# A change to a kernel

A Trainium2 kernel in Tile. Each change is traced through the code before it is run; then its result is given, and at the end why.

## The inputs

From the reference program:

~~~python
D_MODEL = 1024
BATCH = 1
SEQ = 512
DEPTH = 2
CHUNK = 64
Q_BLOCK = 128
HEAD_DIM = 128
N_MIX_HEADS = D_MODEL // HEAD_DIM
MIX_WIDTH = N_MIX_HEADS * HEAD_DIM
A_HEADS = N_MIX_HEADS // 2
B_HEADS = N_MIX_HEADS - A_HEADS
C_HEADS = N_MIX_HEADS // 2
D_HEADS = N_MIX_HEADS - C_HEADS
A_HALF = HEAD_DIM // 2
A_W = A_HEADS * HEAD_DIM
B_W = B_HEADS * HEAD_DIM
C_W = C_HEADS * HEAD_DIM
D_W = D_HEADS * HEAD_DIM
CONV_W = 4
ROPE_THETA = 10000.0
RMS_EPS = 1e-6
PLE_DIM = 256
N_GROUPS = 4
EXPERTS_PER_GROUP = 4
N_EXPERTS = N_GROUPS * EXPERTS_PER_GROUP
TOP_K_IN_GROUP = 2
EXPERT_FF = D_MODEL // 2
EVEN_SPLITS = (A_W, A_W, A_W, B_W, B_W, B_W, B_W, B_HEADS, B_HEADS)
ODD_SPLITS = (C_W, C_W, C_W, C_W, C_HEADS, C_HEADS, D_W, D_W, D_W, D_HEADS)
EVEN_IN = sum(EVEN_SPLITS)
ODD_IN = sum(ODD_SPLITS)
kernel_name = 'hybrid_chunk_causal_trunk'
_first_inputs = setup_inputs
_narrow_inputs = setup_inputs
~~~

The reference program's inputs, by name, type and shape:

~~~text
x: float32 [1, 512, 1024]
p: float32 [2, 1, 512, 256]
norm_mix: float32 [2, 1024]
norm_ffn: float32 [2, 1024]
norm_final: float32 [1024]
ab_w_in: float32 [1, 1024, 3592]
ab_w_out: float32 [1, 1024, 1024]
a_lam_q1: float32 [1, 64]
a_lam_k1: float32 [1, 64]
a_lam_q2: float32 [1, 64]
a_lam_k2: float32 [1, 64]
a_subln: float32 [1, 128]
b_conv: float32 [1, 4, 1024]
b_igate_bias: float32 [1, 4]
b_fgate_bias: float32 [1, 4]
b_norm: float32 [1, 128]
cd_w_in: float32 [1, 1024, 3596]
cd_w_out: float32 [1, 1024, 1024]
c_conv: float32 [1, 4, 1536]
c_a_log: float32 [1, 4]
c_dt_bias: float32 [1, 4]
c_norm: float32 [1, 128]
d_fgate_bias: float32 [1, 4]
moe_w_group: float32 [2, 1024, 4]
moe_b_group: float32 [2, 4]
moe_w_router: float32 [2, 1024, 16]
moe_b_router: float32 [2, 16]
moe_w_gate: float32 [2, 16, 1024, 512]
moe_w_up: float32 [2, 16, 1024, 512]
moe_w_down: float32 [2, 16, 512, 1024]
ple_w_gate: float32 [2, 1024, 1024]
ple_w_proj: float32 [2, 256, 1024]
~~~

## The kernel

This version passes the check below. Parts that the changes do not touch are left out, as marked.

~~~python
import math
from contextlib import ExitStack
import concourse.bass as bass
import concourse.tile as tile
from concourse import mybir
from concourse._compat import with_exitstack
F32 = mybir.dt.float32
F32R = mybir.dt.float32r
BF = mybir.dt.bfloat16
I32 = mybir.dt.int32
AF = mybir.ActivationFunctionType
OP = mybir.AluOpType
AX = mybir.AxisListType
S = 512
DM = 1024
T = 4
KD = 8
NH = 4
HD = 128
NE = 16
FF = 512
EPS = 1e-6
NEG = -1e30
NBLK = 23
C_ID, C_IOTA, C_I16, C_E128, C_ONE, C_PIDX, C_GLOB = 0, 128, 256, 272, 288, 289, 296
C_MT, C_CH, C_LT, C_SEL, C_LOAD = 296, 424, 552, 680, 896
C_MN, C_COS, C_SIN, C_EVEN = 1192, 1704, 2216, 1536
C_BAND, C_RST, C_MP, C_MS, C_MA, C_ODD, C_END = 2728, 3624, 4136, 4264, 4392, 1792, 4520
P_SUB, P_BN, P_CN, P_CB, P_CC, P_GE, P_GO, P_RB, P_END = 0, 1, 2, 3, 35, 83, 86, 89, 91
def _layer_units(layer):
    outs = lambda g: [("out", g, nh, hp) for nh in range(2) for hp in range(2)]
    if layer == 0:
        u = [("T", 2, k) for k in range(4)] + [("gates", 0)]
        for n in range(NH):
            u += [("F", 0, n), ("F", 1, n)]
        u += [("T", 5, k) for k in range(4)] + [("T", 6, k) for k in range(4)]
        for n in range(NH):
            u += [("F", 3, n), ("F", 4, n)]
            if n == 0:
                u += outs(0)
    else:
        u = [("T", 8, k) for k in range(4)] + [("gates", 1)]
        for n in range(NH):
            u += [("F", 0, n), ("F", 1, n), ("F", 2, n), ("F", 3, n)]
        for n in range(NH):
            u += [("F", 6, n), ("F", 7, n)]
            if n == 0:
                u += outs(0)
    u += outs(1)
    if len(u) % 2:
        u += [("pad",)]
    u += [("router", layer), ("p", layer), ("pp", 0), ("pp", 1)]
    for e in range(NE + 1):
        u += [(m, e, k) if e < NE else ("pad",) for m in ("gate", "up") for k in range(4)]
        u += [("down", e - 1, k) if e else ("pad",) for k in range(4)]
    for nh in range(2):
        u += [("pg", nh, k) for k in range(4)]
    return u
UNITS = _layer_units(0) + _layer_units(1)
FIRST = [UNITS.index(("router", l)) // 2 + 2 for l in range(2)]
@with_exitstack
def tile_hybrid_trunk(ctx, tc, x, wst, gains, small, lam, cst, out, stop=None):
    nc = tc.nc
    const = ctx.enter_context(tc.tile_pool(name="const", bufs=1))
    st = ctx.enter_context(tc.tile_pool(name="st", bufs=2))
    psm = ctx.enter_context(tc.tile_pool(name="psm", bufs=4, space=bass.MemoryType.PSUM))
    psw = ctx.enter_context(tc.tile_pool(name="psw", bufs=4, space=bass.MemoryType.PSUM))
    dram = ctx.enter_context(tc.tile_pool(name="dram", bufs=1, space=bass.MemoryType.DRAM))
    mm = nc.tensor.matmul
# ... lines 70 to 72 left out
    tt = nc.vector.tensor_tensor
    nc.scalar.preload_act_table_set("natural_log_exp_and_others")
    h = const.tile([128, T, DM], F32, name="h")
    for t in range(T):
        nc.sync.dma_start(out=h[:, t, :], in_=x[t * 128:(t + 1) * 128, :])
    sm = const.tile([128, P_END], F32, name="sm")
    nc.gpsimd.dma_start(out=sm, in_=small)
    cs = const.tile([128, C_GLOB], F32, name="cs")
    nc.gpsimd.dma_start(out=cs, in_=cst[:, :C_GLOB])
    ident = cs[:, C_ID:C_ID + 128]
    iota = cs[:, C_IOTA:C_IOTA + 128]
    epsc = const.tile([128, 1], F32, name="epsc")
    nc.vector.memset(epsc, EPS)
    onesm = const.tile([128, 128], F32, name="onesm")
    nc.vector.memset(onesm, 1.0)
    onesb = const.tile([128, 128], BF, name="onesb")
    nc.vector.memset(onesb, 1.0)
    identb = const.tile([128, 128], BF, name="identb")
    nc.vector.tensor_copy(identb, ident)
    maskc = const.tile([128, 128], BF, name="maskc")
    maskq = const.tile([128, 128], BF, name="maskq")
    ltri = const.tile([128, 128], BF, name="ltri")
    sel = const.tile([36, NH, 128], F32R, name="sel")
    with tc.tile_pool(name="cload", bufs=1) as cl:
        c2 = cl.tile([128, C_LOAD], F32, name="c2")
# ... lines 98 to 104 left out
        raw = None
        pools = None
    def weights(cx, raw, split):
        W.pools = (cx.enter_context(tc.tile_pool(name="rawp", bufs=raw)),
                   cx.enter_context(tc.tile_pool(name="wp", bufs=split)))
    def unit(kind, a=None):
        while UNITS[W.pos][0] == "pad":
            W.pos += 1
        assert UNITS[W.pos][0] == kind, (UNITS[W.pos], kind)
        c, half = divmod(W.pos, 2)
        if half == 0 or W.raw is None:
            W.raw = W.pools[0].tile([128, 2, 1024], F32, name="raw")
            nc.sync.dma_start(out=W.raw, in_=wst[c])
        src = W.raw[:, half, :]
        hi = W.pools[1].tile([128, 1024], F32R, name="whi")
        nc.scalar.copy(hi, src)
        lo = W.pools[1].tile([128, 1024], F32R, name="wlo")
        nc.vector.tensor_sub(lo, src, hi.bitcast(F32))
        W.pos += 1
        if a:
            return (hi.rearrange("p (a b) -> p a b", a=a), lo.rearrange("p (a b) -> p a b", a=a))
        return hi, lo
    def mm3(ps, l, r, start, stop):
        mm(ps, l[0], r[0], start=start, stop=False)
        mm(ps, l[0], r[1], start=False, stop=False)
        mm(ps, l[1], r[0], start=False, stop=stop)
    def norm_tile(pool, t, gbc):
        sq = pool.tile([128, DM], F32, name="nsq")
        ss = st.tile([128, 2], F32, name="nss", bufs=4)
        act(sq, h[:, t, :], AF.Square, accum_out=ss[:, 0:1])
        act(ss[:, 1:2], ss[:, 0:1], AF.Ln, bias=epsc, scale=1.0 / DM)
        act(ss[:, 0:1], ss[:, 1:2], AF.Exp, scale=-0.5)
        xn = pool.tile([128, DM], F32, name="xn")
        stt(xn, h[:, t, :], ss[:, 0:1], gbc, op0=OP.mult, op1=OP.mult)
        return xn
    def to_T(src, t, xt):
        for half in range(2):
            ps = psw.tile([128, 4, 128], F32, name="w")
            for d in range(4):
                k = 4 * half + d
                nc.tensor.transpose(ps[:, d, :], src[:, k * 128:(k + 1) * 128], ident)
            o = (slice(None), slice(4 * half, 4 * half + 4), slice(t * 128, (t + 1) * 128))
            nc.scalar.copy(xt[0][o], ps)
            nc.vector.tensor_sub(xt[1][o], ps, xt[0][o].bitcast(F32))
    def gain_bc(pool, i):
        g = pool.tile([128, DM], F32, name="gbc", bufs=1)
        nc.scalar.dma_start(out=g, in_=gains[i:i + 1, :].to_broadcast([128, DM]))
        return g
    def proj_f(xt, w):
        ps = psm.tile([128, S], F32, name="m")
        for k in range(KD):
            mm3(ps, (w[0][:, k, :], w[1][:, k, :]), (xt[0][:, k, :], xt[1][:, k, :]), k == 0, k == KD - 1)
        return ps
    def proj_t(xt, emit):
        w = [unit("T", 2) for _ in range(4)]
        for t in range(T):
            ps = psm.tile([128, 512], F32, name="m")
            c = slice(t * 128, (t + 1) * 128)
            for k in range(KD):
                wk = w[k // 2]
                mm3(ps, (xt[0][:, k, c], xt[1][:, k, c]), (wk[0][:, k % 2, :], wk[1][:, k % 2, :]), k == 0, k == 7)
            emit(t, ps)
    def values(xt, pool):
        v = [pool.tile([128, T, HD + 1], F32, name="v", bufs=6) for _ in range(NH)]
        for n in range(NH):
            nc.gpsimd.memset(v[n][:, :, HD:], 1.0)
        def emit(t, ps):
            for n in range(NH):
                nc.scalar.copy(v[n][:, t, :HD], ps[:, n * 128:(n + 1) * 128])
        proj_t(xt, emit)
        return v
    def conv_silu(tmp, ps, wcol, o, scale=1.0):
        acc = tmp()
        act(acc, ps, AF.Copy, scale=sm[:, wcol + 3:wcol + 4])
        for j in range(1, 4):
            stt(acc[:, j:], ps[:, :S - j], sm[:, wcol + 3 - j:wcol + 4 - j], acc[:, j:], op0=OP.mult, op1=OP.add)
        e = tmp()
        nc.gpsimd.tensor_scalar(e, acc, -80.0, None, op0=OP.max)
        act(e, e, AF.Exp, scale=-1.0)
        act(e, e, AF.Ln, bias=1.0)
        act(e, e, AF.Exp, scale=-1.0)
        stt(o, acc, scale, e, op0=OP.mult, op1=OP.mult)
    def rows_split(r, rows):
        nc.vector.memset(r.bitcast(F32), 0.0)
        nc.scalar.copy(r[0:4, :], rows)
        nc.vector.tensor_sub(r[32:36, :], rows, r[0:4, :].bitcast(F32))
    def bcast(rows, n, which=None):
        ps = psw.tile([128, S], F32, name="w")
        mm(ps, (sel if which is None else which)[:, n, :], rows, start=True, stop=True)
        return ps
    def log_sigmoid_rows(r4, ps, r0, bias):
        f, a = r4(), r4()
        ts(f, ps[r0:r0 + 4, :], bias, None, op0=OP.add)
        ts(a, f, -1.0, None, op0=OP.mult)
        tt(a, a, f, op=OP.max)
        act(a, a, AF.Exp, scale=-1.0)
        act(a, a, AF.Ln, bias=1.0)
        stt(f, f, 0.0, a, op0=OP.min, op1=OP.subtract)
        return f, a
    def cols_of(c, rows):
        ps = psw.tile([128, T, NH], F32, name="w")
        for t in range(T):
            nc.tensor.transpose(ps[:, t, :], rows[:, t * 128:(t + 1) * 128], ident[:4, :4])
        nc.vector.tensor_copy(c, ps)
    def mean_ln(tmp, src, scale):
        sq = tmp()
        act(sq, src, AF.Square)
        ps = psw.tile([128, S], F32, name="w")
        mm(ps, onesm, sq, start=True, stop=True)
        l = tmp()
        act(l, ps, AF.Ln, bias=epsc, scale=scale)
        return l
    def out_proj(mix):
        w = [unit("out", 2) for _ in range(4)]
        for t in range(T):
            c = slice(t * 128, (t + 1) * 128)
            for nh in range(2):
                ps = psm.tile([128, 512], F32, name="m")
                for j in range(4):
                    m, wk = mix[j], w[2 * nh + j // 2]
                    mm3(ps, (m[0][:, c], m[1][:, c]), (wk[0][:, j % 2, :], wk[1][:, j % 2, :]), j == 0, j == 3)
                r = slice(nh * 512, (nh + 1) * 512)
                tt(h[:, t, r], h[:, t, r], ps, op=OP.add)
    def softmax_block(p, ps, n):
        nm = st.tile([128, 4], F32, name="nm", bufs=6)
        nc.vector.reduce_max(nm[:, 0:1], ps[:, :n], axis=AX.X)
        ts(nm[:, 1:2], nm[:, 0:1], -1.0, None, op0=OP.mult)
        act(p[:, :n], ps[:, :n], AF.Exp, bias=nm[:, 1:2], accum_out=nm[:, 2:3])
        nc.vector.reciprocal(nm[:, 3:4], nm[:, 2:3])
        return p, nm[:, 3:4]
    def put_T(wt, p, i):
        ps = psw.tile([128, 4, 128], F32, name="w")
        for j in range(i + 1):
            nc.tensor.transpose(ps[:, j, :], p[:, j * 128:(j + 1) * 128], ident)
        nc.scalar.copy(wt[:, :i + 1, i * 128:(i + 1) * 128], ps[:, :i + 1, :])
    def pv(v, wt):
        o = psw.tile([128, S], F32, name="w")
        for j in range(T):
            mm(o[:, j * 128:], v[:, j, :HD], wt[:, j, j * 128:], start=(j == 0), stop=(j == T - 1))
        return o
    def norm_T(pool, gi):
        xt = (pool.tile([128, KD, S], F32R, name="xth"), pool.tile([128, KD, S], F32R, name="xtl"))
        with tc.tile_pool(name="np", bufs=2) as np_:
            g = gain_bc(np_, gi)
            for t in range(T):
                to_T(norm_tile(np_, t, g), t, xt)
        return xt
    def finish(pool, src):
        hi = pool.tile([128, S], F32R, name="mixh", bufs=5)
        lo = pool.tile([128, S], F32R, name="mixl", bufs=5)
        nc.scalar.copy(hi, src)
        nc.vector.tensor_sub(lo, src, hi.bitcast(F32))
        return hi, lo
    def even_mixer():
        with ExitStack() as cx:
            xp = cx.enter_context(tc.tile_pool(name="xp", bufs=1))
            weights(cx, 3, 5)
            xt = norm_T(xp, 0)
            mp = cx.enter_context(tc.tile_pool(name="mp", bufs=2))
            tmp = lambda: mp.tile([128, S], F32, name="tmp", bufs=8)
            ce = mp.tile([128, C_EVEN], F32, name="ce", bufs=1)
# ... lines 266 to 269 left out
            acol = mp.tile([128, T, NH], F32, name="acol", bufs=1)
            ecol = mp.tile([128, T, NH], F32, name="ecol", bufs=1)
            mrs = mp.tile([36, S], F32R, name="mrs", bufs=1)
            lmb = st.tile([128, 4], F32, name="lmb", bufs=1)
            sgain = st.tile([128, 1], F32, name="sgain", bufs=1)
            nlam = lmb[:, 2:3]
            lm = mp.tile([128, 4, 64], F32, name="lm", bufs=1)
            nc.gpsimd.dma_start(out=lm, in_=lam[None].to_broadcast([128, 4, 64]))
            lmt = mp.tile([128, 2, 64], F32, name="lmt", bufs=1)
# ... lines 279 to 285 left out
            va = values(xt, mp)
            gps = proj_f(xt, unit("gates", 8))
            r4 = lambda: tmp()[0:4, :]
            lf, ar = log_sigmoid_rows(r4, gps, 32, sm[32:36, P_GE:P_GE + 1])
            fc = r4()
# ... lines 291 to 303 left out
            for n in range(NH):
                qk = mp.tile([128, 2, S], F32, name="qk")
# ... lines 306 to 308 left out
                sw = mp.tile([128, 2, S], F32, name="sw", bufs=1)
# ... lines 310 to 314 left out
                wt = mp.tile([128, 4, S], F32, name="wt", bufs=1)
                for i in range(T):
                    nk = 128 * (i + 1)
                    pr = []
                    for m in range(2):
                        ps = psw.tile([128, S], F32, name="w")
# ... lines 321 to 324 left out
                    c1 = st.tile([128, 1], F32, name="c1", bufs=4)
# ... lines 326 to 332 left out
                stt(l, o, sgain, l, op0=OP.mult, op1=OP.mult)
                mix.append(finish(mp, l))
            vb = values(xt, mp)
            og = mp.tile([128, T, 512], F32, name="og", bufs=1)
            proj_t(xt, lambda t, ps: ts(og[:, t, :], ps, -80.0, None, op0=OP.max))
            act(og, og, AF.Exp, scale=-1.0)
            act(og, og, AF.Ln, bias=1.0)
            act(og, og, AF.Exp, scale=-1.0)
            mixb = []
            for n in range(NH):
                qk = mp.tile([128, 2, S], F32, name="qk")
                q, k = qk[:, 0, :], qk[:, 1, :]
                conv_silu(tmp, proj_f(xt, unit("F", 8)), P_CB + 4 * n, q)
                conv_silu(tmp, proj_f(xt, unit("F", 8)), P_CB + 4 * (NH + n), k, HD ** -0.5)
                if n == 0:
                    out_proj(mix)
                mb = bcast(mrs, n)
                at = mp.tile([128, 4, S], F32, name="wt", bufs=1)
                for j in range(T):
# ... lines 352 to 354 left out
                    ps = psw.tile([128, S], F32, name="w")
                    mm(ps[:, c], k[:, j * 128:(j + 1) * 128], q[:, c], start=True, stop=True)
                    tt(at[:, j, c], at[:, j, c], ps[:, c], op=OP.mult)
                nd = [psw.tile([128, 2, HD + 1], F32, name="w") for _ in range(2)]
# ... lines 359 to 362 left out
                dn = st.tile([128, 2, T], F32, name="dn")
# ... lines 364 to 379 left out
                ps = psw.tile([128, T, 128], F32, name="w")
                for t in range(T):
                    nc.tensor.transpose(ps[:, t, :], o3[:, t, :], ident)
                ps = ps.rearrange("p t d -> p (t d)")
                hi = mp.tile([128, S], F32R, name="mixh", bufs=5)
                lo = mp.tile([128, S], F32R, name="mixl", bufs=5)
                bn = sm[:, P_BN:P_BN + 1]
                act(hi, ps, AF.Copy, scale=bn)
                stt(lo, ps, bn, hi.bitcast(F32), op0=OP.mult, op1=OP.subtract)
                mixb.append((hi, lo))
            out_proj(mixb)
    def odd_mixer():
        with ExitStack() as cx:
            xp = cx.enter_context(tc.tile_pool(name="xp", bufs=1))
            weights(cx, 2, 5)
            xt = norm_T(xp, 2)
            mp = cx.enter_context(tc.tile_pool(name="mp", bufs=2))
            tmp = lambda: mp.tile([128, S], F32, name="tmp", bufs=16)
            co = mp.tile([128, C_ODD], F32, name="co", bufs=1)
            nc.gpsimd.dma_start(out=co, in_=cst[:, C_BAND:C_BAND + C_ODD])
            band = lambda i: co[:, 128 * i:128 * i + 128][:, None, :].to_broadcast([128, T, 128])
            rst = co[0:4, C_RST - C_BAND:C_RST - C_BAND + S]
            mpos = co[:, C_MP - C_BAND:C_MP - C_BAND + 128]
            mstr = co[:, C_MS - C_BAND:C_MS - C_BAND + 128]
            idb = ident[:, None, :].to_broadcast([128, T, 128])
            q3 = lambda a: a.rearrange("p (c i) -> p c i", c=T)
            blk = lambda a, c: a[:, c * 128:(c + 1) * 128]
            bcol = mp.tile([128, T, NH], F32, name="bcol", bufs=1)
            betc = mp.tile([128, T, NH], F32, name="betc", bufs=1)
            ktc = mp.tile([128, T, NH], F32, name="ktc", bufs=1)
            brs = mp.tile([36, S], F32R, name="brs", bufs=1)
            crs = mp.tile([36, S], F32R, name="crs", bufs=1)
            vd = values(xt, mp)
            gps = proj_f(xt, unit("gates", 8))
            r4 = lambda: tmp()[0:4, :]
            one4 = cs[0:4, C_ONE:C_ONE + 1].to_broadcast([4, S])
            ea = st.tile([4, 1], F32, name="ea", bufs=1)
            act(ea, sm[0:4, P_GO + 1:P_GO + 2], AF.Exp)
# ... lines 418 to 421 left out
            act(sa, sa, AF.Exp, scale=-1.0)
            act(sa, sa, AF.Ln, bias=1.0)
            stt(sp, sp, 0.0, sa, op0=OP.max, op1=OP.add)
            ts(sp, sp, ea, -1.0, op0=OP.mult, op1=OP.mult)
            nc.vector.tensor_tensor_scan(sa, rst, sp, 0.0, op0=OP.mult, op1=OP.add)
            cols_of(bcol, sa)
            rows_split(brs, sa)
            be = r4()
            ts(be, gps[32:36, :], -80.0, None, op0=OP.max)
# ... lines 431 to 436 left out
            lf, fc = log_sigmoid_rows(r4, gps, 64, sm[64:68, P_GO:P_GO + 1])
            nc.vector.tensor_tensor_scan(fc, one4, lf, 0.0, op0=OP.mult, op1=OP.subtract)
            rows_split(crs, fc)
            mix = []
            for n in range(NH):
                q, k, v = tmp(), tmp(), tmp()
                conv_silu(tmp, proj_f(xt, unit("F", 8)), P_CC + 4 * n, q)
                conv_silu(tmp, proj_f(xt, unit("F", 8)), P_CC + 4 * (NH + n), k)
                conv_silu(tmp, proj_f(xt, unit("F", 8)), P_CC + 4 * (2 * NH + n), v)
                gc = tmp()
# ... lines 447 to 452 left out
                dc = st.tile([128, 2, T], F32, name="dc")
# ... lines 454 to 465 left out
                ps = psw.tile([128, T, 128], F32, name="w")
                for c in range(T):
                    nc.tensor.transpose(ps[:, c, :], blk(k, c), ident)
                kt, kd = tmp(), tmp()
                tt(q3(kt), ps, col(ktc[:, :, n]), op=OP.mult)
                tt(q3(kd), ps, col(dc[:, 1, :]), op=OP.mult)
                ps = psw.tile([128, T, 128], F32, name="w")
                for c in range(T):
                    nc.tensor.transpose(ps[:, c, :], blk(v, c), ident)
                vt = tmp()
                tt(q3(vt), ps, col(betc[:, :, n]), op=OP.mult)
                ps = psw.tile([128, T, 128], F32, name="w")
                for c in range(T):
                    mm(ps[:, c, :], blk(k, c), blk(k, c), start=True, stop=True)
                for c in range(T):
                    stt(blk(gn, c), ps[:, c, :], betc[:, c, n:n + 1], blk(gn, c), op0=OP.mult, op1=OP.mult)
                ps = psw.tile([128, T, 128], F32, name="w")
# ... lines 483 to 485 left out
                ps = psw.tile([128, T, 128], F32, name="w")
# ... lines 487 to 492 left out
                ps = psw.tile([128, T, 128], F32, name="w")
# ... lines 494 to 496 left out
                for i in range(1, 7):
                    ps = psw.tile([128, T, 128], F32, name="w")
# ... lines 499 to 501 left out
                    if i < 6:
                        ps = psw.tile([128, T, 128], F32, name="w")
# ... lines 504 to 506 left out
                    ps = psw.tile([128, T, 128], F32, name="w")
                    for c in range(T):
                        mm(ps[:, c, :], blk(xs, c), blk(tv, c), start=True, stop=True)
                    tt(q3(tv), q3(tv), ps, op=OP.add)
                u, w = tmp(), tmp()
                ps = psw.tile([128, T, 128], F32, name="w")
                for c in range(T):
                    mm(ps[:, c, :], blk(kt, c), blk(tv, c), start=True, stop=True)
                nc.scalar.copy(q3(w), ps)
                ps = psw.tile([128, T, 128], F32, name="w")
                for c in range(T):
                    mm(ps[:, c, :], blk(tv, c), blk(vt, c), start=True, stop=True)
                nc.scalar.copy(q3(u), ps)
                o = psw.tile([128, T, 128], F32, name="w")
                sn = None
                for c in range(T):
                    if c:
                        ps = psw.tile([128, 128], F32, name="w")
# ... lines 525 to 528 left out
                    if c < T - 1:
                        ps = psw.tile([128, 128], F32, name="w")
                        mm(ps, blk(kd, c), blk(u, c), start=True, stop=True)
                        s2 = mp.tile([128, 128], F32, name="state")
# ... lines 533 to 547 left out
                mix.append(finish(mp, e))
            mixd = []
            for n in range(NH):
                q, k = tmp(), tmp()
                act(q, proj_f(xt, unit("F", 8)), AF.Copy, scale=HD ** -0.5)
                nc.scalar.copy(k, proj_f(xt, unit("F", 8)))
                if n == 0:
                    out_proj(mix)
                wt = mp.tile([128, 4, S], F32, name="wt", bufs=1)
                for i in range(T):
                    nk = 128 * (i + 1)
                    ps = psw.tile([128, S], F32, name="w")
# ... lines 560 to 564 left out
                    put_T(wt, p, i)
                o = pv(vd[n], wt)
                mixd.append(finish(mp, o))
            out_proj(mixd)
    yrow = dram.tile([NBLK * 128, DM], F32, name="yrow")
    xrow = dram.tile([S, DM], F32, name="xrow")
    def moe(cx, layer):
        kp_ = cx.enter_context(tc.tile_pool(name="kp", bufs=1))
        cw = kp_.tile([128, 2, T], F32, name="cw")
        rowf = kp_.tile([128, 2, T], F32, name="rowf")
        rowi = kp_.tile([128, 2, T], I32, name="rowi")
        exi = kp_.tile([1, 8], I32, name="exi")
        exf = kp_.tile([1, 8], F32, name="exf")
        tokf = kp_.tile([128, NBLK], F32, name="tokf")
        toki = kp_.tile([128, NBLK], I32, name="toki")
        pj = kp_.tile([128, T, DM], F32, name="pj")
        weights(cx, 5, 8)
        with tc.tile_pool(name="ro", bufs=1) as rp:
            xt = (rp.tile([128, KD, S], F32R, name="xth"), rp.tile([128, KD, S], F32R, name="xtl"))
            with tc.tile_pool(name="np", bufs=2) as np_:
# ... lines 585 to 590 left out
            ps = psm.tile([128, S], F32, name="m")
# ... lines 592 to 595 left out
            rl = rp.tile([20, S], F32, name="rl")
            ts(rl, ps[:20, :], sm[:20, P_RB + layer:P_RB + layer + 1], None, op0=OP.add)
            lp = psw.tile([128, T, 20], F32, name="w")
            for t in range(T):
                nc.tensor.transpose(lp[:, t, :], rl[:, t * 128:(t + 1) * 128], ident[:20, :20])
            lg = rp.tile([128, T, 20], F32, name="lg")
# ... lines 602 to 604 left out
            def first_max(v, w, ii, name):
                m = rp.tile([128, T], F32, name=name + "m")
                nc.vector.reduce_max(m, v, axis=AX.X)
                b = lambda a: a[:, :, None].to_broadcast([128, T, w])
                o = rp.tile([128, T, w], F32, name=name + "o")
                tt(o, v, b(m), op=OP.is_equal)
                tt(o, o, ii, op=OP.mult)
                f = rp.tile([128, T], F32, name=name + "f")
                nc.vector.tensor_reduce(f, o, axis=AX.X, op=OP.min)
                tt(o, ii, b(f), op=OP.is_equal)
                return m, o
            gm, go = first_max(lg[:, :, 0:4], 4, i4, "g")
            b4 = lambda a: a[:, :, None].to_broadcast([128, T, 4])
            pen = rp.tile([128, T, 4], F32, name="pen")
            ts(pen, go, -NEG, NEG, op0=OP.mult, op1=OP.add)
            ev = rp.tile([128, T, NE], F32, name="ev")
# ... lines 621 to 623 left out
            ev2 = rp.tile([128, T, NE], F32, name="ev2")
            stt(ev2, o1, 3 * NEG, ev, op0=OP.mult, op1=OP.add)
            m2, o2 = first_max(ev2, NE, i16, "b")
            ob = rp.tile([128, T, NE], BF, name="ob")
            tt(ob, o1, o2, op=OP.add)
            pp = psw.tile([128, T + 1, NE], F32, name="w")
# ... lines 630 to 635 left out
            pos = rp.tile([128, T + 1, NE], F32, name="pos")
            nc.vector.tensor_copy(pos, pp)
            ext = rp.tile([128, 2, NE], F32, name="ext")
# ... lines 639 to 645 left out
            rb = rp.tile([128, NE], F32, name="rb")
# ... lines 647 to 650 left out
            rw = rp.tile([128, 2, T, NE], F32, name="rw")
# ... lines 652 to 659 left out
            slot = rp.tile([128, 2, T], F32, name="slot")
            blkn = rp.tile([128, 2, T], F32, name="blkn")
            om = rp.tile([128, 2, T, NE], F32, name="om")
# ... lines 663 to 670 left out
            wh = rp.tile([128, 2 * T, 128], BF, name="wh")
            wb = rp.tile([128, 2 * T, 2, NBLK], BF, name="wb")
            eqb = rp.tile([128, 2 * T, NBLK], F32, name="eqb")
# ... lines 674 to 676 left out
            tp = psw.tile([128, NBLK], F32, name="w")
# ... lines 678 to 685 left out
            pt = rp.tile([128, T, 4], F32, name="pt")
            tt(pt, lg[:, :, 0:4], b4(gm), op=OP.subtract)
            act(pt, pt, AF.Exp)
            ptop = rp.tile([128, T], F32, name="ptop")
            nc.vector.reduce_sum(ptop, pt, axis=AX.X)
            nc.vector.reciprocal(ptop, ptop)
            ee = rp.tile([128, T], F32, name="ee")
            tt(ee, m2, m1, op=OP.subtract)
            act(ee, ee, AF.Exp)
            er = rp.tile([128, T], F32, name="er")
# ... lines 696 to 699 left out
            xe = rp.tile([1, 8, NE], F32, name="xe")
# ... lines 701 to 707 left out
            for t in range(T):
                c = slice(t * 128, (t + 1) * 128)
                for nh in range(2):
                    ps = psm.tile([128, 512], F32, name="m")
# ... lines 712 to 714 left out
        with tc.tile_pool(name="wk", bufs=2) as wk:
            def gather(idx):
                xg = wk.tile([128, DM], F32, name="xg", bufs=3)
                nc.gpsimd.indirect_dma_start(out=xg, out_offset=None, in_=xrow,
                                             in_offset=bass.IndirectOffsetOnAxis(ap=idx, axis=0))
                return xg
            def turned(xg, emit):
                for half in range(2):
                    ps = psw.tile([128, 4, 128], F32, name="w")
                    for d in range(4):
                        k = 4 * half + d
                        nc.tensor.transpose(ps[:, d, :], xg[:, k * 128:(k + 1) * 128], ident)
                    emit(slice(4 * half, 4 * half + 4), ps)
            def split_x(xg):
                eh = wk.tile([128, KD, 128], F32R, name="eh")
                el = wk.tile([128, KD, 128], F32R, name="el")
                def emit(k, ps):
                    nc.scalar.copy(eh[:, k, :], ps)
                    nc.vector.tensor_sub(el[:, k, :], ps, eh[:, k, :].bitcast(F32))
                turned(xg, emit)
                return eh, el
            def swiglu(g, u):
                s = wk.tile([128, FF], F32, name="sg")
                ts(s, g, -80.0, None, op0=OP.max)
                act(s, s, AF.Exp, scale=-1.0)
                act(s, s, AF.Ln, bias=1.0)
                act(s, s, AF.Exp, scale=-1.0)
                tt(s, s, g, op=OP.mult)
                tt(s, s, u, op=OP.mult)
                ps = psw.tile([128, 4, 128], F32, name="w")
                for f in range(4):
                    nc.tensor.transpose(ps[:, f, :], s[:, f * 128:(f + 1) * 128], ident)
                return ps
# ... lines 748 to 750 left out
            for e in range(NE + 1):
                if e < NE:
# ... lines 753 to 757 left out
                    for m in ("gate", "up"):
                        ps = psm.tile([128, FF], F32, name="m")
# ... lines 760 to 766 left out
                    hh = wk.tile([128, 4, 128], F32R, name="hh")
                    hl = wk.tile([128, 4, 128], F32R, name="hl")
# ... lines 769 to 771 left out
                if e:
                    yp = [psm.tile([128, 512], F32, name="m") for _ in range(2)]
# ... lines 774 to 778 left out
                    y = wk.tile([128, DM], F32, name="y", bufs=3)
# ... lines 780 to 784 left out
            cnt = st.tile([128, 1], F32, name="cnt", bufs=1)
            nc.vector.memset(cnt, 0.0)
            with tc.For_i(0, nx, 1) as xi:
                eq = wk.tile([128, NBLK], F32, name="eq", bufs=1)
                ef = wk.tile([128, 1], F32, name="ef", bufs=1)
                ei = wk.tile([1, 1], I32, name="ei", bufs=1)
                ti = wk.tile([128, 1], I32, name="ti", bufs=1)
# ... lines 792 to 799 left out
                for c in (0, 1, 2, 3, 10, 11):
                    r = W.pools[0].tile([128, 2, 1024], F32, name="raw")
                    nc.sync.dma_start(out=r, in_=wst[bass.ds(ex * 6 + (FIRST[layer] + c), 1)].rearrange("o p a b -> (o p) a b"))
                    wraw.append(r)
                xt_ = wk.tile([128, KD, 128], F32, name="xgt", bufs=1)
                turned(gather(ti), lambda k, ps: nc.vector.tensor_copy(xt_[:, k, :], ps))
                gu = []
                for m in range(2):
                    ps = psm.tile([128, FF], F32, name="m")
# ... lines 809 to 813 left out
                ht = wk.tile([128, 4, 128], F32, name="sg")
                nc.vector.tensor_copy(ht, ps)
                y = wk.tile([128, DM], F32, name="y", bufs=3)
                for nh in range(2):
                    ps = psm.tile([128, 512], F32, name="m")
# ... lines 819 to 825 left out
    def ple(cx, cw, rowi, pj):
        mp = cx.enter_context(tc.tile_pool(name="pl", bufs=1))
        xt = (mp.tile([128, KD, S], F32R, name="xth"), mp.tile([128, KD, S], F32R, name="xtl"))
        for t in range(T):
            for j in range(2):
                yg = mp.tile([128, DM], F32, name="yg", bufs=4)
# ... lines 832 to 836 left out
        for nh in range(2):
            w = [unit("pg", 2) for _ in range(4)]
            for t in range(T):
                ps = psm.tile([128, 512], F32, name="m")
# ... lines 841 to 844 left out
                s = mp.tile([128, 512], F32, name="sg", bufs=3)
# ... lines 846 to 852 left out
    def finish_h():
        for t in range(T):
            nc.sync.dma_start(out=out[t * 128:(t + 1) * 128, :], in_=h[:, t, :])
    for layer in range(2):
        (odd_mixer if layer else even_mixer)()
        if layer == 0:
            with tc.tile_pool(name="zp", bufs=1) as zp:
                zt = zp.tile([128, DM], F32, name="zt")
# ... lines 861 to 870 left out
    with tc.tile_pool(name="np", bufs=2) as np_:
# ... lines 872 to 874 left out
def _constants():
# ... lines 876 to 897 left out
    for i in range(7):
        b = 1 << i
        m = ((p // (2 * b)) == (f // (2 * b))) & ((p // b) % 2 == 1) & ((f // b) % 2 == 0)
        c[:, C_BAND + 128 * i:C_BAND + 128 * (i + 1)] = np.where(m, -1, 0)
    c[:, C_RST:C_RST + S] = (np.arange(S) % 128 != 0)[None, :]
    c[:, C_MP:C_MP + 128] = np.where(f < p, -1e30, 0)
    c[:, C_MS:C_MS + 128] = np.where(f < p, 0, 1e30)
    return c
def _pack(i):
# ... lines 907 to 910 left out
    for layer in range(2):
        w = f["ab_w_in"][0] if layer == 0 else f["cd_w_in"][0]
        wo = f["ab_w_out"][0] if layer == 0 else f["cd_w_out"][0]
        offs = np.concatenate([[0], np.cumsum(widths[layer])])
        kmaj = lambda a: a.reshape(a.shape[0] // 128, 128, a.shape[1]).transpose(1, 0, 2)
        for u in _layer_units(layer):
# ... lines 917 to 926 left out
            elif kind == "F":
                a = offs[u[1]] + 128 * u[2]
                o = kmaj(w[:, a:a + 128])
            elif kind == "out":
                half = u[1] if layer == 0 else u[1]
                r = half * 512 + u[3] * 256
                o = kmaj(wo[r:r + 256, u[2] * 512:(u[2] + 1) * 512])
            elif kind == "router":
                g = np.zeros((DM, 128), np.float32)
                g[:, :4] = f["moe_w_group"][layer]
# ... lines 937 to 971 left out
_NAMES = ["x", "wst", "gains", "small", "lam", "cst"]
def kernel(**inputs):
# ... lines 974 to 981 left out
    for name in _NAMES:
        a = _np.ascontiguousarray(packed[name])
        arrays[f"in_{name}_dram"] = a
        args.append(nc.dram_tensor(f"in_{name}_dram", a.shape, _mybir.dt.from_np(a.dtype), kind="ExternalInput").ap())
    args.append(nc.dram_tensor("out_0_dram", (S, DM), F32, kind="ExternalOutput").ap())
# ... lines 987 to 991 left out
~~~

## The check

Each version is built for the chip and then run in the instruction-level simulator with its race detector on. The run must end, and the outputs must be finite and agree with the reference within bounds. A version can fail by a data race, a semaphore race, a deadlock, NaN or inf, wrong values, a read of memory that it has not written, or a refusal by the build. The simulator fills memory that was never written with NaN and refuses most reads of bytes that still belong to an earlier tile. Tile gives a tile its slot at its first write; tiles of one tag take their slots in the order in which the code first writes them, while other ready work may be reordered; a deadlock over slots is found when the kernel is built. The race detector takes semaphore waits and drains, with what follows from them, as order. Queue order serves between TensorE's matmuls and transposes, except in the row-tile case below; on another engine it does not order a compute instruction's write after an earlier compute instruction's read, whatever the distance. It also counts as data races, when nothing orders them, two engines on one PSUM bank and 32-partition quadrant, reads included; two matmuls from different row tiles of one tiling mode into one bank and quadrant; and two Pool instructions in which different Q7 cores both read or both write the same 16 partitions, the cores being counted from each operand's start partition. A wait on an engine's compute instruction covers its earlier compute instructions. Most reads of SBUF or PSUM bytes last written under another tensor's name are refused, padding included.

## Change 1, to the kernel above

~~~diff
--- before.py
+++ after.py
@@ -25,10 +25,11 @@
 C_ID, C_IOTA, C_I16, C_E128, C_ONE, C_PIDX, C_GLOB = 0, 128, 256, 272, 288, 289, 296
 C_MT, C_CH, C_LT, C_SEL, C_LOAD = 296, 424, 552, 680, 896
 C_MN, C_COS, C_SIN, C_EVEN = 1192, 1704, 2216, 1536
-C_BAND, C_RST, C_MP, C_MS, C_MA, C_ODD, C_END = 2728, 3624, 4136, 4264, 4392, 1792, 4520
+C_BAND, C_MP, C_MS, C_ODD, C_END = 2728, 3624, 3752, 1152, 3880
 P_SUB, P_BN, P_CN, P_CB, P_CC, P_GE, P_GO, P_RB, P_END = 0, 1, 2, 3, 35, 83, 86, 89, 91
+ODD_ORDER = [("C", 0), ("C", 1), ("D", 0), ("C", 2), ("C", 3), ("D", 1), ("D", 2), ("D", 3)]
 def _layer_units(layer):
-    outs = lambda g: [("out", g, nh, hp) for nh in range(2) for hp in range(2)]
+    outs = lambda a, b: [("out", nh, p) for nh in range(2) for p in (a, b)]
     if layer == 0:
         u = [("T", 2, k) for k in range(4)] + [("gates", 0)]
         for n in range(NH):
@@ -36,17 +37,14 @@
         u += [("T", 5, k) for k in range(4)] + [("T", 6, k) for k in range(4)]
         for n in range(NH):
             u += [("F", 3, n), ("F", 4, n)]
-            if n == 0:
-                u += outs(0)
+        u += outs(0, 1) + outs(2, 3)
     else:
         u = [("T", 8, k) for k in range(4)] + [("gates", 1)]
-        for n in range(NH):
-            u += [("F", 0, n), ("F", 1, n), ("F", 2, n), ("F", 3, n)]
-        for n in range(NH):
-            u += [("F", 6, n), ("F", 7, n)]
-            if n == 0:
-                u += outs(0)
-    u += outs(1)
+        for kind, n in ODD_ORDER:
+            u += [("F", i, n) for i in ((0, 1, 2, 3) if kind == "C" else (6, 7))]
+            if (kind, n) == ("D", 1):
+                u += outs(0, 2)
+        u += outs(1, 3)
     if len(u) % 2:
         u += [("pad",)]
     u += [("router", layer), ("p", layer), ("pp", 0), ("pp", 1)]
@@ -164,8 +162,8 @@
                 wk = w[k // 2]
                 mm3(ps, (xt[0][:, k, c], xt[1][:, k, c]), (wk[0][:, k % 2, :], wk[1][:, k % 2, :]), k == 0, k == 7)
             emit(t, ps)
-    def values(xt, pool):
-        v = [pool.tile([128, T, HD + 1], F32, name="v", bufs=6) for _ in range(NH)]
+    def values(xt, pool, bufs):
+        v = [pool.tile([128, T, HD + 1], F32, name="v", bufs=bufs) for _ in range(NH)]
         for n in range(NH):
             nc.gpsimd.memset(v[n][:, :, HD:], 1.0)
         def emit(t, ps):
@@ -237,10 +235,17 @@
         for j in range(i + 1):
             nc.tensor.transpose(ps[:, j, :], p[:, j * 128:(j + 1) * 128], ident)
         nc.scalar.copy(wt[:, :i + 1, i * 128:(i + 1) * 128], ps[:, :i + 1, :])
+    def put_Tj(wt, p, i):
+        ps = psw.tile([128, 4, 128], F32, name="w")
+        for j in range(i + 1):
+            nc.tensor.transpose(ps[:, j, :], p[:, j * 128:(j + 1) * 128], ident)
+        for j in range(i + 1):
+            nc.scalar.copy(wt[j][:, i * 128:(i + 1) * 128], ps[:, j, :])
     def pv(v, wt):
         o = psw.tile([128, S], F32, name="w")
         for j in range(T):
-            mm(o[:, j * 128:], v[:, j, :HD], wt[:, j, j * 128:], start=(j == 0), stop=(j == T - 1))
+            w = wt[j] if isinstance(wt, list) else wt[:, j]
+            mm(o[:, j * 128:], v[:, j, :HD], w[:, j * 128:], start=(j == 0), stop=(j == T - 1))
         return o
     def norm_T(pool, gi):
         xt = (pool.tile([128, KD, S], F32R, name="xth"), pool.tile([128, KD, S], F32R, name="xtl"))
@@ -249,16 +254,16 @@
             for t in range(T):
                 to_T(norm_tile(np_, t, g), t, xt)
         return xt
-    def finish(pool, src):
-        hi = pool.tile([128, S], F32R, name="mixh", bufs=5)
-        lo = pool.tile([128, S], F32R, name="mixl", bufs=5)
+    def finish(pool, src, bufs=7):
+        hi = pool.tile([128, S], F32R, name="mixh", bufs=bufs)
+        lo = pool.tile([128, S], F32R, name="mixl", bufs=bufs)
         nc.scalar.copy(hi, src)
         nc.vector.tensor_sub(lo, src, hi.bitcast(F32))
         return hi, lo
     def even_mixer():
         with ExitStack() as cx:
             xp = cx.enter_context(tc.tile_pool(name="xp", bufs=1))
-            weights(cx, 3, 5)
+            weights(cx, 2, 5)
             xt = norm_T(xp, 0)
             mp = cx.enter_context(tc.tile_pool(name="mp", bufs=2))
             tmp = lambda: mp.tile([128, S], F32, name="tmp", bufs=8)
@@ -283,7 +288,7 @@
             stt(lmb[:, 2:3], lmb[:, 0:1], -1.0, lmb[:, 1:2], op0=OP.mult, op1=OP.add)
             ts(lmb[:, 2:3], lmb[:, 2:3], -lam_init, None, op0=OP.add)
             ts(sgain, sm[:, P_SUB:P_SUB + 1], 1.0 - lam_init, None, op0=OP.mult)
-            va = values(xt, mp)
+            va = values(xt, mp, 6)
             gps = proj_f(xt, unit("gates", 8))
             r4 = lambda: tmp()[0:4, :]
             lf, ar = log_sigmoid_rows(r4, gps, 32, sm[32:36, P_GE:P_GE + 1])
@@ -332,7 +337,7 @@
                 act(l, l, AF.Exp, scale=-0.5)
                 stt(l, o, sgain, l, op0=OP.mult, op1=OP.mult)
                 mix.append(finish(mp, l))
-            vb = values(xt, mp)
+            vb = values(xt, mp, 6)
             og = mp.tile([128, T, 512], F32, name="og", bufs=1)
             proj_t(xt, lambda t, ps: ts(og[:, t, :], ps, -80.0, None, op0=OP.max))
             act(og, og, AF.Exp, scale=-1.0)
@@ -344,7 +349,7 @@
                 q, k = qk[:, 0, :], qk[:, 1, :]
                 conv_silu(tmp, proj_f(xt, unit("F", 8)), P_CB + 4 * n, q)
                 conv_silu(tmp, proj_f(xt, unit("F", 8)), P_CB + 4 * (NH + n), k, HD ** -0.5)
-                if n == 0:
+                if n == NH - 1:
                     out_proj(mix)
                 mb = bcast(mrs, n)
                 at = mp.tile([128, 4, S], F32, name="wt", bufs=1)
@@ -381,8 +386,8 @@
                 for t in range(T):
                     nc.tensor.transpose(ps[:, t, :], o3[:, t, :], ident)
                 ps = ps.rearrange("p t d -> p (t d)")
-                hi = mp.tile([128, S], F32R, name="mixh", bufs=5)
-                lo = mp.tile([128, S], F32R, name="mixl", bufs=5)
+                hi = mp.tile([128, S], F32R, name="mixh", bufs=7)
+                lo = mp.tile([128, S], F32R, name="mixl", bufs=7)
                 bn = sm[:, P_BN:P_BN + 1]
                 act(hi, ps, AF.Copy, scale=bn)
                 stt(lo, ps, bn, hi.bitcast(F32), op0=OP.mult, op1=OP.subtract)
@@ -391,14 +396,13 @@
     def odd_mixer():
         with ExitStack() as cx:
             xp = cx.enter_context(tc.tile_pool(name="xp", bufs=1))
-            weights(cx, 2, 5)
+            weights(cx, 2, 4)
             xt = norm_T(xp, 2)
             mp = cx.enter_context(tc.tile_pool(name="mp", bufs=2))
-            tmp = lambda: mp.tile([128, S], F32, name="tmp", bufs=16)
+            tmp = lambda: mp.tile([128, S], F32, name="tmp", bufs=24)
             co = mp.tile([128, C_ODD], F32, name="co", bufs=1)
             nc.gpsimd.dma_start(out=co, in_=cst[:, C_BAND:C_BAND + C_ODD])
             band = lambda i: co[:, 128 * i:128 * i + 128][:, None, :].to_broadcast([128, T, 128])
-            rst = co[0:4, C_RST - C_BAND:C_RST - C_BAND + S]
             mpos = co[:, C_MP - C_BAND:C_MP - C_BAND + 128]
             mstr = co[:, C_MS - C_BAND:C_MS - C_BAND + 128]
             idb = ident[:, None, :].to_broadcast([128, T, 128])
@@ -409,7 +413,7 @@
             ktc = mp.tile([128, T, NH], F32, name="ktc", bufs=1)
             brs = mp.tile([36, S], F32R, name="brs", bufs=1)
             crs = mp.tile([36, S], F32R, name="crs", bufs=1)
-            vd = values(xt, mp)
+            vd = values(xt, mp, 4)
             gps = proj_f(xt, unit("gates", 8))
             r4 = lambda: tmp()[0:4, :]
             one4 = cs[0:4, C_ONE:C_ONE + 1].to_broadcast([4, S])
@@ -423,7 +427,8 @@
             act(sa, sa, AF.Ln, bias=1.0)
             stt(sp, sp, 0.0, sa, op0=OP.max, op1=OP.add)
             ts(sp, sp, ea, -1.0, op0=OP.mult, op1=OP.mult)
-            nc.vector.tensor_tensor_scan(sa, rst, sp, 0.0, op0=OP.mult, op1=OP.add)
+            for c in range(T):
+                nc.vector.tensor_tensor_scan(blk(sa, c), blk(one4, c), blk(sp, c), 0.0, op0=OP.mult, op1=OP.add)
             cols_of(bcol, sa)
             rows_split(brs, sa)
             be = r4()
@@ -437,8 +442,8 @@
             lf, fc = log_sigmoid_rows(r4, gps, 64, sm[64:68, P_GO:P_GO + 1])
             nc.vector.tensor_tensor_scan(fc, one4, lf, 0.0, op0=OP.mult, op1=OP.subtract)
             rows_split(crs, fc)
-            mix = []
-            for n in range(NH):
+            mix = {}
+            def mixer_c(n):
                 q, k, v = tmp(), tmp(), tmp()
                 conv_silu(tmp, proj_f(xt, unit("F", 8)), P_CC + 4 * n, q)
                 conv_silu(tmp, proj_f(xt, unit("F", 8)), P_CC + 4 * (NH + n), k)
@@ -466,14 +471,13 @@
                 ps = psw.tile([128, T, 128], F32, name="w")
                 for c in range(T):
                     nc.tensor.transpose(ps[:, c, :], blk(k, c), ident)
-                kt, kd = tmp(), tmp()
-                tt(q3(kt), ps, col(ktc[:, :, n]), op=OP.mult)
-                tt(q3(kd), ps, col(dc[:, 1, :]), op=OP.mult)
+                kt = tmp()
+                nc.scalar.copy(q3(kt), ps)
                 ps = psw.tile([128, T, 128], F32, name="w")
                 for c in range(T):
                     nc.tensor.transpose(ps[:, c, :], blk(v, c), ident)
                 vt = tmp()
-                tt(q3(vt), ps, col(betc[:, :, n]), op=OP.mult)
+                nc.scalar.copy(q3(vt), ps)
                 ps = psw.tile([128, T, 128], F32, name="w")
                 for c in range(T):
                     mm(ps[:, c, :], blk(k, c), blk(k, c), start=True, stop=True)
@@ -508,15 +512,19 @@
                     for c in range(T):
                         mm(ps[:, c, :], blk(xs, c), blk(tv, c), start=True, stop=True)
                     tt(q3(tv), q3(tv), ps, op=OP.add)
-                u, w = tmp(), tmp()
+                u, w, tb = tmp(), tmp(), tmp()
+                tt(q3(tb), q3(tv), col(betc[:, :, n]), op=OP.mult)
+                ps = psw.tile([128, T, 128], F32, name="w")
+                for c in range(T):
+                    mm(ps[:, c, :], blk(tb, c), blk(vt, c), start=True, stop=True)
+                nc.scalar.copy(q3(u), ps)
+                tt(q3(tv), q3(tv), col(ktc[:, :, n]), op=OP.mult)
                 ps = psw.tile([128, T, 128], F32, name="w")
                 for c in range(T):
                     mm(ps[:, c, :], blk(kt, c), blk(tv, c), start=True, stop=True)
                 nc.scalar.copy(q3(w), ps)
-                ps = psw.tile([128, T, 128], F32, name="w")
-                for c in range(T):
-                    mm(ps[:, c, :], blk(tv, c), blk(vt, c), start=True, stop=True)
-                nc.scalar.copy(q3(u), ps)
+                kd = tmp()
+                tt(q3(kd), q3(kt), col(dc[:, 1, :]), op=OP.mult)
                 o = psw.tile([128, T, 128], F32, name="w")
                 sn = None
                 for c in range(T):
@@ -545,15 +553,12 @@
                 act(e, e, AF.Exp, scale=-1.0)
                 stt(e, oo, sm[:, P_CN:P_CN + 1], e, op0=OP.mult, op1=OP.mult)
                 tt(e, e, gc, op=OP.mult)
-                mix.append(finish(mp, e))
-            mixd = []
-            for n in range(NH):
+                mix["C", n] = finish(mp, e, 6)
+            def mixer_d(n):
                 q, k = tmp(), tmp()
                 act(q, proj_f(xt, unit("F", 8)), AF.Copy, scale=HD ** -0.5)
                 nc.scalar.copy(k, proj_f(xt, unit("F", 8)))
-                if n == 0:
-                    out_proj(mix)
-                wt = mp.tile([128, 4, S], F32, name="wt", bufs=1)
+                wt = [tmp() for _ in range(T)]
                 for i in range(T):
                     nk = 128 * (i + 1)
                     ps = psw.tile([128, S], F32, name="w")
@@ -562,10 +567,14 @@
                     mm(ps[:, nk - 128:nk], identb, maskq, start=False, stop=True)
                     p, r = softmax_block(tmp(), ps, nk)
                     ts(p[:, :nk], p[:, :nk], r, None, op0=OP.mult)
-                    put_T(wt, p, i)
+                    put_Tj(wt, p, i)
                 o = pv(vd[n], wt)
-                mixd.append(finish(mp, o))
-            out_proj(mixd)
+                mix["D", n] = finish(mp, o, 6)
+            for kind, n in ODD_ORDER:
+                (mixer_c if kind == "C" else mixer_d)(n)
+                if (kind, n) == ("D", 1):
+                    out_proj([mix["C", 0], mix["C", 1], mix["D", 0], mix["D", 1]])
+            out_proj([mix["C", 2], mix["C", 3], mix["D", 2], mix["D", 3]])
     yrow = dram.tile([NBLK * 128, DM], F32, name="yrow")
     xrow = dram.tile([S, DM], F32, name="xrow")
     def moe(cx, layer):
@@ -899,7 +908,6 @@
         b = 1 << i
         m = ((p // (2 * b)) == (f // (2 * b))) & ((p // b) % 2 == 1) & ((f // b) % 2 == 0)
         c[:, C_BAND + 128 * i:C_BAND + 128 * (i + 1)] = np.where(m, -1, 0)
-    c[:, C_RST:C_RST + S] = (np.arange(S) % 128 != 0)[None, :]
     c[:, C_MP:C_MP + 128] = np.where(f < p, -1e30, 0)
     c[:, C_MS:C_MS + 128] = np.where(f < p, 0, 1e30)
     return c
@@ -928,9 +936,7 @@
                 a = offs[u[1]] + 128 * u[2]
                 o = kmaj(w[:, a:a + 128])
             elif kind == "out":
-                half = u[1] if layer == 0 else u[1]
-                r = half * 512 + u[3] * 256
-                o = kmaj(wo[r:r + 256, u[2] * 512:(u[2] + 1) * 512])
+                o = kmaj(wo[u[2] * 256:(u[2] + 1) * 256, u[1] * 512:(u[1] + 1) * 512])
             elif kind == "router":
                 g = np.zeros((DM, 128), np.float32)
                 g[:, :4] = f["moe_w_group"][layer]
~~~

### Trace

1. The hunks in the diff's order.
- Constants: C_RST and C_MA go; C_MP 3624, C_MS 3752, C_ODD 1152, C_END 3880. ODD_ORDER is new, and `outs` takes two row blocks.
- `_layer_units`: the even `out` units move to the end; the odd order follows ODD_ORDER.
- `values`: gains a `bufs` argument (tag v).
- `put_Tj` is new; `pv` accepts a list.
- `finish`: tags mixh/mixl take `bufs`, default 7.
- Even mixer: raw 3→2, `values(..., 6)`, out_proj(mix) at n == 3, mixh/mixl 7.
- Odd mixer: split weights 5→4, tmp 16→24, no `rst`, v at 4, and the scan runs per chunk.
- mixer_c: kt and vt become raw copies; tb is new; tv is scaled in place; kd is made later from kt.
- mixer_d: wt becomes four tmp tiles; the mix dict and the ODD_ORDER loop follow.
- `_constants` loses the reset row; `_pack` changes the out slicing.

2. Constants. The band holds 7·128 = 896 columns from 2728, ending at 3624 = C_MP. C_MS = 3752 and the end is 3880. C_ODD = 3880 − 2728 = 1152, so the load `cst[:, C_BAND:C_BAND + C_ODD]` ends at C_END exactly. `mstr` is columns 1024..1151 of `co`, inside 1152. The fills of C_MP and C_MS follow the same names. Could an unseen line still name C_MA or C_RST? Part of `_constants` is left out; every printed use of C_RST is removed, and no printed line other than the definition names C_MA.

3. Unit order, layer 0. The code consumes T(2), gates, F0/F1 pairs, T5, T6, then F3/F4 per n. At n = 3 it takes F(3,3), F(4,3), and then out_proj(mix) takes four `out` units, while the final out_proj(mixb) takes four more. The list has F3/F4 for all n, then `outs(0, 1) + outs(2, 3)`, which agrees. The count is 4+1+8+8+8+8 = 37 as before, so the pad and FIRST stay put.

4. Unit order, layer 1. C0 takes 4 F units, C1 4, D0 2, C2 4, C3 4, D1 2, then outs(0,2); D2 2, D3 2, then outs(1,3). The driver loop runs mixers in ODD_ORDER and calls out_proj after ("D",1). The total is 5+16+8+8 = 37, unchanged. Each C mixer prints three conv projections; its fourth F unit, for the gate, belongs to the left-out lines after `gc = tmp()`, as in the old list of four per n.

5. Packed rows against consumed heads. outs(0,2) gives (nh0,p0),(nh0,p2),(nh1,p0),(nh1,p2). out_proj uses `w[2 * nh + j // 2]`: for nh=0, j=0,1 uses p0 (rows 0..255, heads C0, C1), and j=2,3 uses p2 (rows 512..767, D0, D1). The call passes C0, C1, D0, D1. The second call uses p1 (C2, C3) and p3 (D2, D3), matching its arguments. `u[1]` selects 512 columns, `u[2]` 256 rows; 256×512 gives [128,2,512], which is what `unit("out", 2)` views. In layer 0, p0 and p1 are rows 0..511, the A heads, and p2, p3 the B heads. Values agree.

6. mixh/mixl slots, even. mix holds 4. mixb adds one each at n = 0, 1, 2: seven held, and bufs is 7. At n = 3 out_proj(mix) comes before the eighth `act(hi, ...)`, so its readers precede that write and can release slots. Both the literal 7 and the default 7 share the tag. No cycle.

7. mixh/mixl slots, odd. At the first out_proj C0, C1, D0, C2, C3, D1 are held: six of six. out_proj then reads C0, C1, D0, D1, freeing four. D2 and D3 take the seventh and eighth; whether by reuse of the first two slots or any free one, C0 and C1 are released by then.

8. Weight slots. Odd wp has 4 of each of whi and wlo. proj_t and out_proj hold four units at once: exactly enough, because earlier units' readers precede in code. Can raw with 2 block? A raw tile is read only by the two splits of its halves, neither of which waits for a later raw. Four units starting at an odd position span three raws, but the first is done after one split, so nothing circular arises.

9. tmp slots. mixer_d holds q, k, four wt, p, plus any short-lived tile in the omitted lines. First writes go p0, wt[0], p1, wt[1] and so on; p is released after its transposes. In mixer_c the old code fitted 16 with kt, kd, vt, u and w. The new one adds tb, delays kd, and keeps kt longer: at most about one more live tile against eight more slots. Write order is tb, u, w, kd, each waiting only on earlier work.

10. Space, odd, in bytes of change: wp −8192, tmp +16384, co −2560, v −2·2080 = −4160 (2064 padded to 2080), wt −8192, mix +4096. The sum is −2624. Even: raw −8192, mix +2·2·2048 = +8192, net zero. Neither grows.

11. Scan. `blk(one4, c)` slices a stride-0 view to [4,128]; one4 was already a scan operand. Old: state = rst·state + sp with rst zero at columns 0, 128, 256, 384. New: four scans from 0.0 with factor one. Same sums over 128 columns. `blk` is defined above. Chunks 0..3 cover all 512 columns of sa, so cols_of and rows_split read fresh data. All inputs start at partition 0, so the Trainium skill's page on the Vector engine gives no hang between quadrants.

12. mixer_c algebra. A matmul contracts over partitions. u[i,d] = Σ_j tv[j,i]·betc[j]·v[j,d]; the factor moves from vt to tb, on the same index j and chunk c. w[d,i] = Σ_j k[j,d]·ktc[j]·tv[j,i]; the factor moves from kt to tv. Is tv scaled before tb reads it? `tt(q3(tb), q3(tv), ...)` is written before `tt(q3(tv), q3(tv), col(ktc...))`, and Tile tracks the overwrite after that read. The u matmul reads tb, not tv. kd = raw kt·dc, equal to the old ps·dc, and kt is still raw because ktc now goes into tv. If an omitted line between used kt or vt, it would differ; none printed does.

13. Legality and new functions. The copies of ps to q3(kt) and q3(vt) are ScalarE from PSUM to SBUF, one bank of 2 KiB. kd has two SBUF inputs starting at partition 0. Inside mixer_c and mixer_d the printed locals q, k, v, ps, u, w, e are assigned before use; tmp, blk, q3, brs-type names come from the enclosing scope. mix is mutated by item, so the closure holds.

14. put_Tj and pv. For i=0 column block 0 of wt[0] is written; i=1 writes block 1 of wt[0] and wt[1]; i=3 writes block 3 of all four. pv reads wt[j] from column j·128: wt[3] columns 384..511 are written at i=3, wt[1] columns 128..511 at i=1..3. Unwritten leading columns are never read. p is read only below nk = 128(i+1). In the tile branch `wt[:, j]` then `[:, j * 128:]` equals the old index. The ScalarE copies read ps after the transposes on one bank; Tile orders the pair, as the Trainium skill's PSUM page requires per bank and quadrant.

15. Weighing. Nothing printed leads to a failure. The riskiest new access is pv's read of the four tmp tiles, three of them partly written, closed by `w[:, j * 128:]` against put_Tj's writes for every i ≥ j. Residual risk lies in omitted lines naming C_MA, kt or vt, and in unseen liveness. The forecast is a pass.

Verdict before the run: it passes the check (chance of passing: 90 in 100).

### Result

The version passed the check.

## Why change 1 passed

A near version deadlocked:

~~~text
DeadlockException: Deadlock detected!
Tile raw_8660 (needed by I-8661, InstDMACopy from kernel.py::115) is waiting for a slot of tag 'raw' (without tag= or offset=, a tile's tag is its name) of pool 'rawp' (bufs=2); all of that tag's slots are held by raw_8365, raw_8515.
Tile whi_8485 (needed by I-8486, InstTensorCopy from kernel.py::118) is waiting for a slot of tag 'whi' (without tag= or offset=, a tile's tag is its name) of pool 'wp' (bufs=4); all of that tag's slots are held by whi_8351, whi_8357, whi_8361, whi_8367.
[cut]
~~~

From that version to this one:

~~~diff
--- before.py
+++ after.py
@@ -554,5 +554,5 @@
                 stt(e, oo, sm[:, P_CN:P_CN + 1], e, op0=OP.mult, op1=OP.mult)
                 tt(e, e, gc, op=OP.mult)
-                mix["C", n] = finish(mp, e, 5)
+                mix["C", n] = finish(mp, e, 6)
             def mixer_d(n):
                 q, k = tmp(), tmp()
@@ -570,5 +570,5 @@
                     put_Tj(wt, p, i)
                 o = pv(vd[n], wt)
-                mix["D", n] = finish(mp, o, 5)
+                mix["D", n] = finish(mp, o, 6)
             for kind, n in ODD_ORDER:
                 (mixer_c if kind == "C" else mixer_d)(n)
~~~

The easiest place to break was the mixh/mixl tags of the odd mixer. `ODD_ORDER` runs C0, C1, D0, C2, C3, D1 before the first `out_proj`, so six pairs are written, and the first is not read by `out_proj` until after the sixth is made. `finish(mp, e, 6)` and `finish(mp, o, 6)` give exactly six slots. That call then reads C0, C1, D0 and D1, freeing four for D2 and D3.

With 5, D1's pair needs a slot that only this `out_proj` can free, and `out_proj` needs D1. The printed message does not name mixh or mixl; it shows the likely pile-up behind that cycle. Four whi are held, which fits the four `out` units at positions 25 to 28 of layer 1, loaded ahead of stuck matmuls. `raw_8365`, between `whi_8361` and `whi_8367`, fits position 28; its other half, position 29, is D2's first unit, fitting the waiting `whi_8485`. That tile cannot be written, so its raw stays held and `raw_8660` waits.

Only the two counts differ between the versions, so the cause is well pinned. The deciding rule, that a tile waits for a slot of its tag until an earlier one is released, comes from the message and the stated check.

On a chip. No chip run of this version is shown, and a pass in the simulator leaves that open.

The trace in hindsight. Step 7 decided it: "six of six" held before the first `out_proj`, with four released after it, is the count the near version misses by one. Steps 6 and 8 count the even mixer's seven pairs and the four weight slots rightly. Step 15 called pv's read the riskiest access rather than this zero-margin tag, though step 7 had closed it.

Step 9's liveness and step 12's doubt about other uses of kt and vt rested partly on left-out lines; the pass settles those, and the doubt about C_MA in step 2.

To carry over. When a change reorders producers so that results pile up before a joint consumer, count the tiles of that tag written before the consumer's first read and not yet released, and compare with `bufs`. A deadlock message may list tags queued behind the short one, so look for the tag whose count the change altered.
